# A change to a kernel

A Trainium2 kernel in raw Bass. Each change is traced through the code before it is run; then its result is given, and at the end why.

## The inputs

From the reference program:

~~~python
D_MODEL = 1024
BATCH = 1
SEQ = 512
DEPTH = 1
D_MIX = D_MODEL
ATT_WIDTH = D_MIX // 2
HGRN_WIDTH = D_MIX - ATT_WIDTH
ATT_HEADS = 4
ATT_VDIM = ATT_WIDTH // ATT_HEADS
ATT_QKDIM = ATT_VDIM // 2
HGRN_HEADS = 4
HGRN_VDIM = HGRN_WIDTH // HGRN_HEADS
HGRN_EXPAND = 128
HGRN_FDIM = HGRN_HEADS * HGRN_EXPAND
N_GROUPS = 4
EXPERTS_PER_GROUP = 8
TOP_K = 2
D_EXPERT = 512
ROPE_THETA = 10000.0
NORM_EPS = 1e-6
SUBLN_EPS = 1e-5
Q_BLOCK = 128
CHUNK = 64
IN_COLS = 3 * ATT_WIDTH + 3 * HGRN_FDIM + 2 * HGRN_WIDTH
kernel_name = 'hymba_diffattn_hgrn2_hmoe_encoder'
_drawn_inputs = setup_inputs
def setup_inputs(seed: int = 0) -> dict:
    key = jax.random.key(seed)
    ks = jax.random.split(key, 20)
    f32 = jnp.float32
    nrm = lambda k, shp, s: jax.random.normal(k, shp, f32) * s
    L, D, G, E, F = DEPTH, D_MODEL, N_GROUPS, EXPERTS_PER_GROUP, D_EXPERT
    return {
        'x': nrm(ks[0], (BATCH, SEQ, D), 1.0),
        'w_in': nrm(ks[1], (L, D, IN_COLS), D ** -0.5),
        'w_out': nrm(ks[2], (L, D_MIX, D), D_MIX ** -0.5),
        'g_mix': 1.0 + nrm(ks[3], (L, D), 0.02),
        'lam_params': nrm(ks[4], (L, 4, ATT_QKDIM), 0.1),
        'subln_g': 1.0 + nrm(ks[5], (L, ATT_VDIM), 0.02),
        'hgrn_gnorm_g': 1.0 + nrm(ks[6], (L, HGRN_VDIM), 0.02),
        'hgrn_lb': nrm(ks[7], (2, L + 1, HGRN_FDIM), 0.1),
        'g_ffn': 1.0 + nrm(ks[8], (L, D), 0.02),
        'w_gr': nrm(ks[9], (L, D, G), D ** -0.5),
        'b_gr': nrm(ks[10], (L, G), 0.01),
        'w_er': nrm(ks[11], (L, G, D, E), D ** -0.5),
        'b_er': nrm(ks[12], (L, G, E), 0.01),
        'w_gate': nrm(ks[13], (L, G, E, D, F), D ** -0.5),
        'w_up': nrm(ks[14], (L, G, E, D, F), D ** -0.5),
        'w_down': nrm(ks[15], (L, G, E, F, D), F ** -0.5),
        'g_final': 1.0 + nrm(ks[16], (D,), 0.02),
    }
def setup_inputs(seed=0):
    import zlib
    import numpy as np
    out = dict(_drawn_inputs(seed))
    spreads = {}
    factors = {'lam_params': 91.472,
     'subln_g': 8.564,
     'hgrn_gnorm_g': 12.247,
     'hgrn_lb': 6.718,
     'b_gr': 24.059,
     'b_er': 19.931,
     'g_final': 23.401,
     'g_ffn': 5.352}
    for name, (base, spread) in spreads.items():
        noise = np.random.default_rng([zlib.crc32(name.encode()), seed]).standard_normal(out[name].shape)
        drawn = base * np.exp(spread * noise) if base else spread * noise
        out[name] = __import__('jax').numpy.asarray(drawn.astype(out[name].dtype))
    for name, factor in factors.items():
        out[name] = (out[name] * factor).astype(out[name].dtype)
    return out
~~~

## The kernel

This version passes the check below. Parts that the changes do not touch are left out, as marked.

~~~python
from contextlib import ExitStack
import concourse.bass as bass
import numpy as np
from concourse import mybir
ALU = mybir.AluOpType
ACT = mybir.ActivationFunctionType
F32 = mybir.dt.float32
I32 = mybir.dt.int32
X = mybir.AxisListType.X
P = 128
T = 512
D = 1024
NT = T // P
NK = D // P
H = 4
HD = 128
QD = 64
SLICES = 8
NG, NE, NX = 4, 8, 32
F = 512
# ... lines 21 to 30 left out
def small_constants():
# ... lines 32 to 36 left out
    named = {
        "ident": np.eye(P),
# ... lines 39 to 43 left out
        "key4": every(np.arange(NG, 0, -1)),
# ... lines 45 to 51 left out
    at, n = {}, 0
    for name, a in named.items():
        at[name] = (n, a.shape[1])
        n += a.shape[1]
    return np.concatenate([np.asarray(a, np.float32) for a in named.values()], 1), at
# ... lines 57 to 69 left out
    return both(sums), both(picks)
def slot_rows():
    token = np.arange(T).reshape(NT, P).T
    rows = np.zeros((P, NT, 2, 4), np.int32)
    rows[..., 0] = token[:, :, None]
    rows[..., 1] = 2 * token[:, :, None] + np.arange(2)
# ... lines 76 to 86 stand in the diff
    scratch_t = nc.dram_tensor("slot_table", [TABW * CAP, 4], I32, kind="Internal").ap()
    scratch_y = nc.dram_tensor("pair_rows", [2 * T, D], F32, kind="Internal").ap()
    w_in = a["w_in"][0].rearrange("(k p) (s h c) -> k p s h c", p=P, s=SLICES, h=H)
    w_out = a["w_out"][0].rearrange("(k p) n -> p k n", p=P)
    w_gate = a["w_gate"][0].rearrange("g e (p k) f -> (g e) p (k f)", p=P)
    w_up = a["w_up"][0].rearrange("g e (p k) f -> (g e) p (k f)", p=P)
    w_down = a["w_down"][0].rearrange("g e (p k) d -> (g e) p (k d)", p=P)
    x_tiles = a["x"][0].rearrange("(j p) d -> p j d", p=P)
    out_tiles = out[0].rearrange("(j p) d -> p j d", p=P)
    ctx = ExitStack()
    with ctx:
        KB = 1024
        base = (nc.sbuf_base + 31) // 32 * 32
        end = nc.sbuf_usable_end - base
        def region(start, stop):
            cursor = [start]
            def place(name, shape, dt=F32):
                size = 4 * int(np.prod(shape))
                at = cursor[0]
                cursor[0] += (size + 31) // 32 * 32
                assert cursor[0] <= stop, (name, cursor[0], stop)
                return nc.alloc_sbuf_tensor_at(name, [P, *shape], dt, offset=base + at)
            return place
        x_sb = region(0, 16 * KB)("x_sb", [NT, D])
        mixer_x = region(0, 16 * KB)
        decay = mixer_x("decay", [2, 8, P])
        ke = mixer_x("ke", [2, 7, P])
        hT = region(16 * KB, 32 * KB)("hT", [NK, T])
        WE = 3 * NK * F
        ring_at = region(32 * KB, 128 * KB)
        ring = [ring_at(f"ring{p}", [WE]) for p in range(2)]
        front0 = region(32 * KB, 80 * KB)
# ... lines 119 to 125 left out
        kend = front0("kend", [2, P])
        state = front0("state", [P])
        front1 = region(80 * KB, 128 * KB)
        w_sb = front1("w_sb", [NK * SLICES * P])
        qk = front1("qk", [NT, 2 * HD])
# ... lines 131 to 136 stand in the diff
        g_ffn = keep("g_ffn_sb", [D])
        g_fin = keep("g_fin_sb", [D])
        cols = keep("cols", [NK + 2])
        lam = keep("lam", [8])
        stat = keep("stat", [64])
        br = keep("br", [NG + NX])
# ... lines 143 to 150 left out
        shared = 128 * KB + sum(
            (4 * n + 31) // 32 * 32 for n in
            (sum(n for _, n in const_at.values()), D, D, NK + 2, 8, 64, NG + NX, TABW * 4, NT * 8, NT * 2,
             MAXB - NX + 1, 2, 2, 2, 8))
        front2 = region(shared, end)
        catT = front2("catT", [2 * H, T])
        qe = front2("qe", [3, 8, P])
        x2_pad = front2("x2_pad", [KB])
        lb1 = x2_pad[:, :].rearrange("p (d n) -> p d n", d=2)
        sg = front2("sg", [NT, 4, P])
        lb = front2("lb", [2, H * HD])
# ... lines 162 to 164 left out
        square = front2("square", [D])
# ... lines 166 to 170 left out
        route_at = region(shared + 32 * KB, end)
        x2 = region(shared + 16 * KB, shared + 32 * KB)("x2", [NT, D])
        moe = region(shared, shared + 32 * KB)
        xg = [moe(f"xg{p}", [D]) for p in range(2)]
        xT = [moe(f"xT{p}", [NK, CAP]) for p in range(2)]
# ... lines 176 to 178 left out
        ysb = [moe(f"ysb{p}", [D]) for p in range(2)]
        wr = region(shared, shared + 16 * KB)
        logit = route_at("logit", [NT, NG + NX])
# ... lines 182 to 189 left out
        ps = ctx.enter_context(nc.psum_tensor("ps", [P, 8, 512], F32))
# ... lines 191 to 193 left out
        ident, before, ones = cc("ident"), cc("before"), cc("ones")
        router = wr("router", [NK, NG + NX])
        def sem(name):
            return ctx.enter_context(nc.semaphore(name))
        const_in = sem("const_in")
        x_in = sem("x_in")
# ... lines 200 to 206 stand in the diff
        slots_out = sem("slots_out")
        tab_in = sem("tab_in")
        gate_in = [sem(f"gate_in{p}") for p in range(2)]
        up_in = [sem(f"up_in{p}") for p in range(2)]
        down_in = [sem(f"down_in{p}") for p in range(2)]
        gathered = [sem(f"gathered{p}") for p in range(2)]
# ... lines 213 to 218 left out
        x_rstd = sem("x_rstd")
# ... lines 220 to 224 left out
        p0_left = sem("p0_left")
        p1_left = sem("p1_left")
        roped = sem("roped")
        gated = sem("gated")
        logged = sem("logged")
        taken = sem("taken")
        turned_ps = sem("turned_ps")
# ... lines 232 to 237 left out
        att_pv = sem("att_pv")
# ... lines 239 to 248 left out
        chunk_ps = sem("chunk_ps")
        chunk_o = sem("chunk_o")
        chunk_s = sem("chunk_s")
        head_sq = sem("head_sq")
        head_rstd = sem("head_rstd")
        head_norm = sem("head_norm")
# ... lines 255 to 260 stand in the diff
        f_normed = sem("f_normed")
        f_turned = sem("f_turned")
        f_turned_sb = sem("f_turned_sb")
        logits_ps = sem("logits_ps")
        route = sem("route")
        route_exp = sem("route_exp")
        ranked = sem("ranked")
        routed = sem("routed")
        idx_ready = sem("idx_ready")
        sidx_ready = sem("sidx_ready")
# ... lines 271 to 275 left out
        hid_done = sem("hid_done")
# ... lines 277 to 286 left out
        block = ctx.enter_context(nc.Block())
        N_CONST = 10
        STEPS = 8
        chunk_of = lambda i: i if i < NT else 2 * NT - 1 - i
        s_before = lambda i: i - (i > NT - 1)
# ... lines 292 to 297 stand in the diff
            for j in range(NT):
                sp.dma_start(x_sb[:, j, :], x_tiles[:, j, :]).then_inc(x_in, 16)
            sp.dma_start(cst[:, :], a["c_small"]).then_inc(const_in, 16)
            sp.dma_start(cols[:, 0:NK], a["g_mix"][0].rearrange("(k p) -> p k", p=P),
                         allow_slow_non_contiguous=True).then_inc(const_in, 16)
            sp.dma_start(cols[:, NK:NK + 1], a["subln_g"][0].rearrange("(p o) -> p o", o=1),
                         allow_slow_non_contiguous=True).then_inc(const_in, 16)
            sp.dma_start(cols[:, NK + 1:NK + 2], a["hgrn_gnorm_g"][0].rearrange("(p o) -> p o", o=1),
                         allow_slow_non_contiguous=True).then_inc(const_in, 16)
            def load_head(h, n):
                for k in range(NK):
                    at = (2 * k + n) * 4 * P
                    sp.dma_start(w_sb[:, at:at + 4 * P].rearrange("p (s c) -> p s c", s=4),
# ... lines 311 to 314 left out
            for d in range(2):
                for r, to in ((0, lb[:, d, :]), (1, lb1[:, d, :])):
                    sp.dma_start(to, a["hgrn_lb"][d, r:r + 1, :].to_broadcast([P, H * HD])).then_inc(const_in, 16)
            sp.dma_start(br[:, 0:NG], a["b_gr"].to_broadcast([P, NG])).then_inc(const_in, 16)
# ... lines 319 to 321 left out
            sp.dma_start(br[:, NG:], a["b_er"].rearrange("l g e -> l (g e)").to_broadcast([P, NX])).then_inc(tables_in, 16)
            sp.dma_start(g_ffn[:, :], a["g_ffn"].to_broadcast([P, D])).then_inc(tables_in, 16)
            sp.dma_start(g_fin[:, :], a["g_final"].rearrange("(o n) -> o n", o=1).to_broadcast([P, D])).then_inc(tables_in, 16)
            sp.dma_start(rows[:, :, :, :].rearrange("p a b c -> p (a b c)"), a["c_rows"]).then_inc(tables_in, 16)
            sp.dma_start(scratch_t, a["c_empty"]).then_inc(table_clear, 16)
            with sp.Fori(1, H) as h:
                for n in range(2):
# ... lines 329 to 339 stand in the diff
            def load_down(p, e):
                sp.dma_start(ring[p][:, 2 * NK * F:], w_down[e]).then_inc(down_in[p], 16)
            load_in(0, 0)
            load_down(0, 0)
            sp.wait_ge(mixed, 2 * NT)
            sp.dma_start(router[:, :, 0:NG], a["w_gr"][0].rearrange("(k p) g -> p k g", p=P)).then_inc(router_in, 16)
            for g in range(NG):
                sp.dma_start(router[:, :, NG + g * NE:NG + (g + 1) * NE],
                             a["w_er"][0, g].rearrange("(k p) e -> p k e", p=P)).then_inc(router_in, 16)
            load_in(1, 1)
            load_down(1, 1)
            for j in range(NT):
                sp.wait_ge(f_normed, j + 1)
                sp.dma_start(scratch_h[j * P:(j + 1) * P, :], x2[:, j, :]).then_inc(rows_out, 16)
            sp.wait_ge(slots_out, 2 * NT * 16)
            by_slot = scratch_t.rearrange("(b s) w -> s b w", s=CAP)
            for half in range(2):
                sp.dma_start(tab[half * CAP:(half + 1) * CAP, :, :], by_slot).then_inc(tab_in, 16)
# ... lines 358 to 365 left out
            sp.wait_ge(routed, 1)
# ... lines 367 to 376 left out
            for j in range(NT):
                sp.wait_ge(l_out, j + 1)
                sp.dma_start(out_tiles[:, j, :], x_sb[:, j, :]).then_inc(stored, 16)
            sp.wait_ge(stored, NT * 16)
        @block.gpsimd
        def _(pool):
            def rsqrt(dst, src):
                return pool.tensor_tensor(dst, src, cc("power")[:, 0:dst.shape[-1]], ALU.pow)
            pool.wait_ge(const_in, N_CONST * 16)
            pool.wait_ge(x_sq, NT)
            pool.tensor_scalar(stat[:, 4:8], stat[:, 0:4], 1.0 / D, 1e-6, ALU.mult, ALU.add).then_inc(x_rstd, 1)
# ... lines 388 to 401 stand in the diff
                    kT = turned[:, 3 + d, c * P:(c + 1) * P]
                    pool.wait_ge(decayed, h * STEPS + i + 1)
                    if i >= 2:
                        pool.wait_ge(pairs_ps, h * STEPS + i - 1)
                        pool.wait_ge(kend_ps, h * STEPS + i - 1)
                    pool.tensor_tensor(ke[:, b, :, :], decay[:, b, 1:8, :], kT.unsqueeze(1).to_broadcast([P, 7, P]),
# ... lines 408 to 417 stand in the diff
                pool.tensor_scalar(stat[:, 40 + j:41 + j], stat[:, 36 + j:37 + j], 1.0 / D, 1e-6, ALU.mult, ALU.add).then_inc(f_rstd, 1)
                pool.wait_ge(f_rstd, 2 * j + 1)
                rsqrt(stat[:, 44 + j:45 + j], stat[:, 40 + j:41 + j]).then_inc(f_rstd, 1)
            pool.wait_ge(table_clear, 16)
            pool.wait_ge(routed, 1)
            for j in range(NT):
                for c in range(2):
                    pool.indirect_dma_start(scratch_t, bass.IndirectOffsetOnAxis(ap=pos[:, j, c:c + 1], axis=0),
                                            rows[:, j, c, :], None).then_inc(slots_out, 16)
            pool.wait_ge(tab_in, 32)
# ... lines 428 to 434 stand in the diff
                b = 2 * t + p
                pool.wait_ge(xT_ps, b + 1)
                gather(b + PREF, p)
# ... lines 438 to 444 stand in the diff
                                        ysb[p][0:CAP, :], None, bounds_check=2 * T - 1,
                                        oob_is_err=False).then_inc(scattered[p], 16)
            gather(0, 0)
            gather(1, 1)
            for p in range(2):
# ... lines 450 to 462 left out
            for j in range(NT):
                pool.wait_ge(l_sq, j + 1)
                pool.tensor_scalar(stat[:, 52 + j:53 + j], stat[:, 48 + j:49 + j], 1.0 / D, 1e-6, ALU.mult, ALU.add).then_inc(l_rstd, 1)
                pool.wait_ge(l_rstd, 2 * j + 1)
                rsqrt(stat[:, 56 + j:57 + j], stat[:, 52 + j:53 + j]).then_inc(l_rstd, 1)
        R = {}
        @block.vector
        def _(dve):
# ... lines 471 to 480 left out
            dve.tensor_reduce(lam[:, 0:2], square[:, 256:384].rearrange("p (a c) -> p a c", a=2), X, ALU.add).then_inc(prep, 1)
            dve.tensor_tensor(lb[:, :, :].rearrange("p a b -> p (a b)"), x2_pad[:, :],
                              lb[:, :, :].rearrange("p a b -> p (a b)"), ALU.subtract).then_inc(prep, 1)
            dve.wait_ge(lb_exp, 2)
            dve.tensor_scalar(lb[:, :, :], lb[:, :, :], 1.0, None, ALU.add).then_inc(prep, 1)
# ... lines 486 to 489 left out
            dve.tensor_scalar(lam[:, 4:5], lam[:, 5:6], -LAMBDA_INIT, None, ALU.add).then_inc(prep, 1)
            dve.tensor_scalar(cols[:, NK:NK + 1], cols[:, NK:NK + 1], 1.0 - LAMBDA_INIT, None, ALU.mult).then_inc(prep, 1)
            dve.wait_ge(prep, 8)
            dve.wait_ge(tables_in, 8 * 16)
            def leave_piece(g, q):
                n, j = q // NT, q % NT
                if n == 0:
# ... lines 497 to 502 left out
                    dve.wait_ge(p0_left, g * 2 * NT + 2 * (j + 1))
                    if not isinstance(g, int) and j == 0:
                        dve.wait_ge(turned_ps, g * 5 - 3)
# ... lines 506 to 512 left out
                    dve.tensor_tensor(xo, xo, turn[:, :, :], ALU.add).then_inc(roped, 1)
# ... lines 514 to 516 left out
                dve.wait_ge(p1_left, g * 3 * NT + 3 * (j + 1))
                dve.tensor_scalar(sg[:, j, :, :], sg[:, j, :, :], 1.0, None, ALU.add).then_inc(gated, 1)
                dve.wait_ge(gated, g0 + 1)
                dve.reciprocal(sg[:, j, :, :], sg[:, j, :, :]).then_inc(gated, 1)
                dve.wait_ge(gated, g0 + 2)
                dve.tensor_scalar(kk, kk, -1.0, 1.0, ALU.mult, ALU.add).then_inc(gated, 1)
                dve.tensor_tensor(sg[:, j, 0, :], sg[:, j, 0, :], vq[:, j, P:], ALU.mult).then_inc(gated, 1)
                dve.wait_ge(gated, g0 + 3)
                cols_h = slice(0, P) if isinstance(g, int) else bass.ds(g * P, P)
                dve.tensor_tensor(lbk[:, :, :], lb[:, :, cols_h], kk, ALU.mult).then_inc(gated, 1)
                dve.tensor_tensor(sg[:, j, 3, :], sg[:, j, 3, :], ig[:, j, P:], ALU.mult).then_inc(gated, 1)
                dve.wait_ge(gated, g0 + 5)
                dve.tensor_tensor(kk, kk, lbk[:, :, :], ALU.subtract).then_inc(gated, 1)
            def head(h, ahead):
# ... lines 531 to 536 stand in the diff
                    dve.tensor_reduce(mx, ps[:, 2:4, :], X, ALU.max).then_inc(att_steps, 1)
                    dve.wait_ge(att_steps, n + 1)
                    dve.tensor_scalar(nb(j), mx, -SCALE, None, ALU.mult).then_inc(att_steps, 1)
                    dve.wait_ge(att_exp, h * 2 * NT + 2 * j + 2)
                    dve.reciprocal(rl(j), al(j)).then_inc(att_steps, 1)
                    dve.wait_ge(att_steps, n + 3)
                    dve.tensor_scalar(ratio, al(j)[:, 0:1], rl(j)[:, 1:2], lam[:, 4:5], ALU.mult, ALU.mult).then_inc(att_steps, 1)
                    dve.wait_ge(att_steps, n + 4)
                    dve.scalar_tensor_tensor(probs[:, j % 2, 0, :], probs[:, j % 2, 1, :], ratio, probs[:, j % 2, 0, :],
                                             ALU.mult, ALU.add).then_inc(att_steps, 1)
# ... lines 547 to 551 left out
                for i in range(STEPS):
# ... lines 553 to 561 left out
                    dve.tensor_reduce(pairs_sb[:, i % 2, :], picked[:, :, :].rearrange("p l t -> p t l"), X, ALU.add).then_inc(pairs_left, 1)
# ... lines 563 to 570 left out
                dve.tensor_tensor(sq[:, 0:4, :], oa[:, :, :], oa[:, :, :], ALU.mult).then_inc(head_sq, 1)
                dve.tensor_tensor(sq[:, 4:8, :], oh[:, :, :], oh[:, :, :], ALU.mult).then_inc(head_sq, 1)
                dve.wait_ge(head_sq, h * 4 + 2)
                dve.tensor_reduce(stat[:, 12:16], sq[:, 0:4, :], X, ALU.add).then_inc(head_sq, 1)
                dve.tensor_reduce(stat[:, 16:20], sq[:, 4:8, :], X, ALU.add).then_inc(head_sq, 1)
                leave_slot(NT + STEPS - 1)
                dve.wait_ge(head_rstd, h * 3 + 3)
                dve.tensor_tensor(oa[:, :, :], oa[:, :, :], stat[:, 28:32].unsqueeze(2).to_broadcast([P, NT, P]),
                                  ALU.mult).then_inc(head_norm, 1)
                dve.tensor_tensor(oh[:, :, :], oh[:, :, :], stat[:, 32:36].unsqueeze(2).to_broadcast([P, NT, P]),
                                  ALU.mult).then_inc(head_norm, 1)
                dve.wait_ge(taken, h * 3 + 3)
                dve.wait_ge(head_norm, h * 3 + 2)
                dve.tensor_tensor(oh[:, :, :], oh[:, :, :], gate_now[:, :, :], ALU.mult).then_inc(head_norm, 1)
                leave_slot(NT + STEPS)
            def leave_att(h, j):
                if j == 0:
                    dve.wait_ge(head_turned, h * 2)
                dve.wait_ge(att_pv, h * NT + j + 1)
                dve.tensor_scalar(oa[:, j, :], ps[:, 6 + j % 2, 0:P], rl(j)[:, 0:1], None, ALU.mult).then_inc(att_o, 1)
            def scale_q(h, i):
# ... lines 592 to 594 left out
                if i >= 3:
                    dve.wait_ge(chunk_ps, h * STEPS + i - 2)
# ... lines 597 to 601 left out
            def leave_chunk(h, i):
                d, c = i // NT, chunk_of(i)
                dve.wait_ge(chunk_ps, h * STEPS + i + 1)
                if d == 0:
                    dve.tensor_copy(oh[:, c, :], ps[:, 7, 0:P]).then_inc(chunk_o, 1)
                else:
                    dve.wait_ge(chunk_o, h * STEPS + i)
                    dve.tensor_tensor(oh[:, c, :], oh[:, c, :], ps[:, 7, 0:P], ALU.add).then_inc(chunk_o, 1)
# ... lines 610 to 612 left out
                    if i:
                        dve.wait_ge(chunk_s, h * 6 + s_before(i))
                    dve.tensor_copy(state[:, :], ps[:, 7, P:2 * P]).then_inc(chunk_s, 1)
                else:
                    dve.wait_ge(dec_kept, h * STEPS + i + 1)
# ... lines 618 to 639 stand in the diff
                ins.then_inc(route, 1)
                dve.wait_ge(route, count[0])
                if name:
# ... lines 643 to 650 stand in the diff
            gd = r_a[:, 0:NT * NG].rearrange("p (j g) -> p j g", j=NT)
            go = r_b[:, 0:NT * NG].rearrange("p (j g) -> p j g", j=NT)
            gmax, kmax, psum_g, m1, m2 = (rs[:, n:n + NT] for n in (0, 4, 8, 12, 24))
            dlt, x12, pg, w1, w2 = (rs[:, n:n + NT] for n in (16, 20, 28, 32, 36))
            step(dve.tensor_reduce(gmax, lg, X, ALU.max))
            step(dve.tensor_tensor(gd, lg, bt(t4(gmax), NT, NG), ALU.subtract), "gdiff")
# ... lines 657 to 661 left out
            first_of(go, lg, gmax, "key4", NG)
            by_group = slot[:, :, :].rearrange("p j (g e) -> p j g e", g=NG)
            for g in range(NG):
# ... lines 665 to 667 left out
            step(dve.tensor_tensor(es, by_group[:, :, 0, :], by_group[:, :, 1, :], ALU.add))
            step(dve.tensor_tensor(es, es, by_group[:, :, 2, :], ALU.add))
            step(dve.tensor_tensor(es, es, by_group[:, :, 3, :], ALU.add))
# ... lines 671 to 674 left out
            step(dve.scalar_tensor_tensor(es, o1, NEG, es, ALU.mult, ALU.add))
# ... lines 676 to 678 left out
            for c, o in ((0, o1), (1, o2)):
                for g in range(NG):
                    step(dve.tensor_tensor(po[:, c, :, g * NE:(g + 1) * NE], o, bt(go[:, :, g:g + 1], NT, NE), ALU.mult))
            step(dve.tensor_tensor(member[:, :, :], po[:, 0, :, :], po[:, 1, :, :], ALU.add), "member")
            dve.wait_ge(route_exp, 2)
            step(dve.tensor_reduce(psum_g, gd, X, ALU.add))
            step(dve.reciprocal(pg, psum_g))
            step(dve.tensor_scalar(w1, x12, 1.0, None, ALU.add))
# ... lines 687 to 692 left out
            dve.wait_ge(ranked, 1)
# ... lines 694 to 699 left out
            step(dve.tensor_reduce(nx, w7, X, ALU.add))
            ww = wide[:, :].rearrange("p (e j) -> p e j", j=NX)
            step(dve.tensor_tensor(ww, bt(nx.unsqueeze(1), NX, NX), cc("le").rearrange("p (e j) -> p e j", j=NX), ALU.mult))
            step(dve.tensor_reduce(oend, ww, X, ALU.add))
            step(dve.tensor_tensor(jump, oend, nx, ALU.subtract))
            step(dve.scalar_tensor_tensor(jump, jump, float(CAP), cc("jump0"), ALU.mult, ALU.add))
# ... lines 706 to 708 left out
            step(dve.tensor_tensor(slot[:, :, :], slot[:, :, :], bt(cc("base").unsqueeze(1), NT, NX), ALU.add))
            step(dve.tensor_tensor(slot[:, :, :], slot[:, :, :], big, ALU.add))
            for c in range(2):
                step(dve.tensor_tensor(big, po[:, c, :, :], slot[:, :, :], ALU.mult))
                step(dve.tensor_reduce(rs[:, 40 + 4 * c:44 + 4 * c], big, X, ALU.add))
                step(dve.tensor_copy(pos[:, :, c:c + 1].rearrange("p j o -> p (j o)"), rs[:, 40 + 4 * c:44 + 4 * c]))
            nov = MAXB - NX
            wo = wide[:, 0:nov * NX].rearrange("p (j e) -> p j e", e=NX)
            step(dve.tensor_tensor(wo, bt(cc("jj").unsqueeze(2), nov, NX), bt(oend.unsqueeze(1), nov, NX), ALU.is_ge))
            step(dve.tensor_reduce(rs[:, 64:64 + nov], wo, X, ALU.add))
            step(dve.tensor_scalar(rs[:, 64:64 + nov], rs[:, 64:64 + nov], float(NX - 1), None, ALU.min))
            step(dve.tensor_copy(eid[:, 0:nov], rs[:, 64:64 + nov]))
            dve.tensor_copy(eid[:, nov:nov + 1], oend[:, NX - 1:NX]).then_inc(routed, 1)
            dve.wait_ge(tab_in, 32)
            def expert(t, p, first):
# ... lines 724 to 727 left out
                dve.scalar_tensor_tensor(hid[p][CAP:P, :], ps[CAP:P, 2 + p, :], wslot[CAP:P, p, :], sl[p][CAP:P, :],
                                         ALU.mult, ALU.mult).then_inc(hid_done, 1)
# ... lines 730 to 738 left out
            dve.wait_ge(routed, 1)
# ... lines 740 to 744 left out
            for j in range(NT):
                dve.wait_ge(y_in, NT * 16)
                dve.tensor_tensor(x_sb[:, j, :], x_sb[:, j, :], y_pairs[:, j, 0, :], ALU.add).then_inc(summed, 1)
                dve.wait_ge(summed, 2 * j + 1)
                dve.tensor_tensor(x_sb[:, j, :], x_sb[:, j, :], y_pairs[:, j, 1, :], ALU.add).then_inc(summed, 1)
            for j in range(NT):
                dve.wait_ge(l_rstd, 2 * j + 2)
                dve.scalar_tensor_tensor(x_sb[:, j, :], x_sb[:, j, :], stat[:, 56 + j:57 + j], g_fin[:, :],
                                         ALU.mult, ALU.mult).then_inc(l_out, 1)
        @block.scalar
        def _(act):
            for j in range(NT):
# ... lines 757 to 759 left out
                act.activation(catT[:, 0:2, :].rearrange("p a b -> p (a b)"), x_sb[:, j, :], ACT.Square,
                               accum_out=stat[:, j:j + 1]).then_inc(x_sq, 1)
            act.wait_ge(x_rstd, 2)
            for j in range(NT):
                act.activation(x_sb[:, j, :], x_sb[:, j, :], ACT.Copy, scale=stat[:, 8 + j:9 + j]).then_inc(x_normed, 1)
# ... lines 765 to 768 left out
            for k in range(NK):
                act.wait_ge(x_turned, k + 1)
                ins = act.activation(hT[:, k, :], ps[:, k % 2, :], ACT.Copy, scale=cols[:, k:k + 1])
                ins.then_inc(head_done if k == NK - 1 else hT_ready, 1)
            def leave_piece(g, q):
                n, j = q // NT, q % NT
                bank = ps[:, j % 2, :]
                act.wait_ge(projected, g * 2 * NT + q + 1)
                if n == 0:
                    if not isinstance(g, int) and j == 0:
                        act.wait_ge(taken, g * 3 - 2)
                        act.wait_ge(turned_ps, g * 5)
                    act.activation(vq[:, j, :], bank[:, 256:512], ACT.Copy).then_inc(p0_left, 1)
                    act.activation(sg[:, j, 0, :], bank[:, 384:512], ACT.Exp, scale=-1.0).then_inc(p0_left, 1)
                    return
                if not isinstance(g, int) and j == 0:
                    act.wait_ge(taken, g * 3)
                    act.wait_ge(logged, g)
                act.activation(sg[:, j, 1:3, :], bank[:, 0:256], ACT.Exp, scale=-1.0).then_inc(p1_left, 1)
                act.activation(sg[:, j, 3, :], bank[:, 384:512], ACT.Exp, scale=-1.0).then_inc(p1_left, 1)
                act.activation(ig[:, j, :], bank[:, 256:512], ACT.Copy).then_inc(p1_left, 1)
            def head(h, ahead):
                def leave_slot(s):
                    for q in pieces_of[s] if ahead else ():
                        leave_piece(h + 1, q)
                def leave_turn(n):
                    act.wait_ge(turned_ps, h * 5 + n + 1)
                    act.activation(turned[:, n, :], ps[:, 4 + n % 4, :], ACT.Copy).then_inc(turned_sb, 1)
# ... lines 797 to 802 left out
                for j in range(NT):
# ... lines 804 to 815 left out
                    if j >= 2:
                        act.wait_ge(att_pv, h * NT + j - 1)
                    act.activation(probsT[:, j % 2, :], ps[:, 4 + j % 2, :], ACT.Copy).then_inc(probsT_sb, 1)
# ... lines 819 to 828 left out
                for i in range(STEPS):
# ... lines 830 to 832 left out
                    if i >= 2:
                        act.wait_ge(chunk_ps, h * STEPS + i - 1)
                    act.activation(kend[:, i % 2, :], ps[:, 6, 0:P], ACT.Copy).then_inc(kend_left, 1)
# ... lines 836 to 838 left out
                at = (lambda o: slice(h + o, h + o + 1)) if isinstance(h, int) else (lambda o: bass.ds(h + o, 1))
                act.activation(catT[:, at(0), :].rearrange("p a t -> p (a t)"), ps[:, 6, :], ACT.Copy,
                               scale=cols[:, NK:NK + 1]).then_inc(cat_a, 1)
                act.wait_ge(head_turned, h * 2 + 2)
                act.activation(catT[:, at(H), :].rearrange("p a t -> p (a t)"), ps[:, 7, :], ACT.Copy,
                               scale=cols[:, NK + 1:NK + 2]).then_inc(head_done, 1)
            for q in range(2 * NT):
                leave_piece(0, q)
# ... lines 847 to 860 stand in the diff
            act.activation(rs[:, 20:24], rs[:, 16:20], ACT.Exp).then_inc(route_exp, 1)
            def leave_xT(b, p):
                act.wait_ge(xT_ps, b + 1)
                act.activation(xT[p][:, :, :].rearrange("p k s -> p (k s)"), ps[:, p, :], ACT.Copy).then_inc(xT_sb, 1)
            def expert(t, p, first):
# ... lines 866 to 870 left out
                act.activation(hidT[p][:, :, :].rearrange("p k s -> p (k s)"), ps[:, 4 + p, 0:NF * CAP], ACT.Copy).then_inc(hidT_sb, 1)
# ... lines 872 to 874 left out
                act.activation(ysb[p][0:CAP, 0:F], ps[0:CAP, 6 + p, :], ACT.Copy).then_inc(y_lo, 1)
# ... lines 876 to 886 left out
            for j in range(NT):
# ... lines 888 to 890 left out
                act.activation(ring[1][:, 0:D], x_sb[:, j, :], ACT.Square, accum_out=stat[:, 48 + j:49 + j]).then_inc(l_sq, 1)
        @block.tensor
        def _(pe):
            pe.wait_ge(const_in, N_CONST * 16)
            for k in range(NK):
# ... lines 896 to 899 left out
                for j in range(NT):
                    ins = pe.transpose(ps[:, k % 2, j * P:(j + 1) * P], x_sb[:, j, k * P:(k + 1) * P], ident)
                ins.then_inc(x_turned, 1)
            def part(g, u):
                q = u // 2
                n, j = q // NT, q % NT
                if u % 2 == 0:
                    if j == 0:
                        pe.wait_ge(w_landed[n], g * NK * 16 + NK * 16)
                    if n == 0 and j < 2:
                        if not isinstance(g, int):
                            pe.wait_ge(p1_left, g * 3 * NT + 3 * (j - 1))
                    elif n == 0 or j < 2:
                        pe.wait_ge(roped, g * 4 * NT + 4 * (j - 1 + NT * n))
                    else:
                        pe.wait_ge(p1_left, g * 3 * NT + 3 * (j - 1))
                for k in range(u % 2 * NK // 2, (u % 2 + 1) * NK // 2):
                    ins = pe.matmul(ps[:, j % 2, :], hT[:, k, j * P:(j + 1) * P],
# ... lines 918 to 927 stand in the diff
                        ins = pe.transpose(ps[:, 4 + n % 4, j * P:(j + 1) * P], src, ident)
                    ins.then_inc(turned_ps, 1)
                def values(j):
                    pe.wait_ge(probsT_sb, h * NT + j + 1)
                    pe.wait_ge(taken, h * 3 + 1)
# ... lines 933 to 937 left out
                    ins.then_inc(att_pv, 1)
# ... lines 939 to 942 left out
                for j in range(NT):
# ... lines 944 to 950 left out
                    if j == 0:
                        pe.wait_ge(gated, h * 7 * NT + 7 * NT)
# ... lines 953 to 961 left out
                    for c in range(NT):
                        ins = pe.transpose(ps[:, 4 + j % 2, c * P:(c + 1) * P], probs[:, j % 2, 0, c * P:(c + 1) * P], ident)
# ... lines 964 to 977 left out
                def chunk(i):
# ... lines 979 to 981 left out
                    if i == 0:
                        pe.wait_ge(att_o, h * NT + NT)
                        pe.wait_ge(taken, h * 3 + 2)
# ... lines 985 to 993 left out
                    ins.then_inc(chunk_ps, 1)
                decay_sums(0)
                values(NT - 1)
                for i in range(STEPS):
# ... lines 998 to 1018 left out
                    pe.transpose(ps[:, 6, 0:P], ke[:, i % 2, 6, :], ident).then_inc(kend_ps, 1)
# ... lines 1020 to 1023 left out
                for n, src in enumerate((oa, oh)):
                    pe.wait_ge(head_norm, h * 3 + (1 if n == 0 else 3))
                    for j in range(NT):
                        ins = pe.transpose(ps[:, 6 + n, j * P:(j + 1) * P], src[:, j, :], ident)
                    ins.then_inc(head_turned, 1)
            pe.wait_ge(head_done, 1)
            for u in range(4 * NT):
                part(0, u)
            with pe.Fori(0, H - 1) as h:
                head(h, True)
# ... lines 1034 to 1061 stand in the diff
                    ins = pe.matmul(ps[:, 3, j * NX:(j + 1) * NX], before if i == j else ones, member[:, i, :],
# ... lines 1063 to 1069 stand in the diff
                ins.then_inc(xT_ps, 1)
            def expert(t, p, first):
                b = 2 * t + p
                pe.wait_ge(xT_sb, b + 1)
                pe.wait_ge(gate_in[p], 16 * t + 16)
                pe.wait_ge(up_in[p], 16 * t + 16)
                for k in range(NK):
                    for n in range(2):
                        ins = pe.matmul(ps[n * CAP:(n + 1) * CAP, 2 + p, :], xT[p][:, k, :],
# ... lines 1079 to 1085 stand in the diff
                ins.then_inc(hidT_ps, 1)
                pe.wait_ge(hidT_sb, b + 1)
                pe.wait_ge(down_in[p], 16 * t + 16)
                if not first:
                    pe.wait_ge(y_lo, b - 1)
                    pe.wait_ge(y_hi, b - 1)
                for k in range(NF):
                    for n in range(2):
                        at = 2 * NK * F + k * D + n * 512
                        ins = pe.matmul(ps[n * CAP:(n + 1) * CAP, 6 + p, :], hidT[p][:, k, :], ring[p][:, at:at + 512],
# ... lines 1096 to 1103 left out
            pe.wait_ge(routed, 1)
# ... lines 1105 to 1109 left out
_INS = ["x", "w_in", "w_out", "g_mix", "lam_params", "subln_g", "hgrn_gnorm_g", "hgrn_lb", "g_ffn",
        "w_gr", "b_gr", "w_er", "b_er", "w_gate", "w_up", "w_down", "g_final"]
def kernel(**inputs):
# ... lines 1113 to 1122 left out
    out = nc.dram_tensor("out_0", (1, T, D), F32, kind="ExternalOutput").ap()
# ... lines 1124 to 1126 left out
~~~

## The check

Each version is built for the chip and then run in the instruction-level simulator with its race detector on. The run must end, and the outputs must be finite and agree with the reference within bounds. A version can fail by a data race, a semaphore race, a deadlock, NaN or inf, wrong values, a read of memory that it has not written, or a refusal by the build. The simulator fills memory that was never written with NaN and refuses most reads of bytes that still belong to an earlier tile. The race detector takes semaphore waits and drains, with what follows from them, as order. Queue order serves between TensorE's matmuls and transposes, except in the row-tile case below; on another engine it does not order a compute instruction's write after an earlier compute instruction's read, whatever the distance. It also counts as data races, when nothing orders them, two engines on one PSUM bank and 32-partition quadrant, reads included; two matmuls from different row tiles of one tiling mode into one bank and quadrant; and two Pool instructions in which different Q7 cores both read or both write the same 16 partitions, the cores being counted from each operand's start partition. A wait on an engine's compute instruction covers its earlier compute instructions. Most reads of SBUF or PSUM bytes last written under another tensor's name are refused, padding included.

## Change 1, to the kernel above

~~~diff
--- before.py
+++ after.py
@@ -76,11 +76,11 @@
     empty = np.zeros((TABW * CAP, 4), np.int32)
     empty[:, 1] = NOPAIR
     return rows.reshape(P, -1), empty
-def wait_apart(eng, held, n, sem, value):
-    if not isinstance(value, int):
-        value = eng.to_reg(value)
+def wait_apart(eng, held, n, *waits):
+    waits = [(sem, v if isinstance(v, int) else eng.to_reg(v)) for sem, v in waits]
     eng.wait_ge(held, n)
-    eng.wait_ge(sem, value)
+    for sem, v in waits:
+        eng.wait_ge(sem, v)
 def encoder_block(nc, a, out):
     const_at = small_constants()[1]
     scratch_h = nc.dram_tensor("normed_rows", [T, D], F32, kind="Internal").ap()
@@ -131,6 +131,7 @@
         vq = front1("vq", [NT, 2 * HD])
         ig = front1("ig", [NT, 2 * HD])
         lng = front1("lng", [NT, 2, P])
+        x_part = region(80 * KB + 4 * NK * SLICES * P, 128 * KB)("x_part", [NT - 1, D])
         y_pairs = region(32 * KB, 64 * KB)("y_pairs", [NT, 2, D])
         keep = region(128 * KB, end)
         cst = keep("cst", [sum(n for _, n in const_at.values())])
@@ -200,7 +201,7 @@
         x_again = sem("x_again")
         tables_in = sem("tables_in")
         w_landed = [sem(f"w_landed{n}") for n in range(2)]
-        wout_in = sem("wout_in")
+        wout_in = [sem(f"wout_in{n}") for n in range(2)]
         router_in = sem("router_in")
         table_clear = sem("table_clear")
         rows_out = sem("rows_out")
@@ -255,6 +256,8 @@
         head_turned = sem("head_turned")
         cat_a = sem("cat_a")
         mixed = sem("mixed")
+        mixed_part = sem("mixed_part")
+        part_added = sem("part_added")
         residual = sem("residual")
         f_sq = sem("f_sq")
         f_rstd = sem("f_rstd")
@@ -292,6 +295,12 @@
         LAST = (NT - 1, 2 * NT - 1)
         PARTS = (2, 2, 2, 2, 1, 1, 1, 1, 1, 1, 1, 1, 0)
         parts_of = [range(sum(PARTS[:s]), sum(PARTS[:s + 1])) for s in range(len(PARTS))]
+        LAST_PARTS = (0, 2, 2, 2, 1, 1, 1, 1, 1, 1, 1, 1, 2)
+        last_parts_of = [range(sum(LAST_PARTS[:s]), sum(LAST_PARTS[:s + 1])) for s in range(len(PARTS))]
+        last_pieces_of = [[u // 2 for u in r if u % 2] for r in last_parts_of]
+        EARLY = [k for k in range(2 * H) if k % H < H - 1]
+        LATE = [k for k in range(2 * H) if k % H == H - 1]
+        part_x = lambda j: x_part[:, j, :] if j < NT - 1 else x2_pad[:, :]
         pieces_of = [[u // 2 for u in r if u % 2] for r in parts_of]
         @block.sync
         def _(sp):
@@ -329,11 +338,14 @@
                     sp.wait_ge(projected, h * 8 - 4 + 4 * n)
                     load_head(h, n)
             sp.wait_ge(projected, H * 8)
-            sp.dma_start(w_sb[:, :].rearrange("p (k n) -> p k n", k=NK), w_out).then_inc(wout_in, 16)
+            for k in EARLY + LATE:
+                sp.dma_start(w_sb[:, k * D:(k + 1) * D], w_out[:, k, :]).then_inc(wout_in[k in LATE], 16)
+            sp.wait_ge(turned_ps, 5 * H - 3)
+            sp.wait_ge(taken, 3 * H)
+            for j in range(NT):
+                sp.dma_start(part_x(j), x_tiles[:, j, :]).then_inc(x_again, 16)
             sp.wait_ge(head_done, H + 1)
             sp.wait_ge(cat_a, H)
-            for j in range(NT):
-                sp.dma_start(x_sb[:, j, :], x_tiles[:, j, :]).then_inc(x_again, 16)
             def load_in(p, e):
                 sp.dma_start(ring[p][:, 0:NK * F], w_gate[e]).then_inc(gate_in[p], 16)
                 sp.dma_start(ring[p][:, NK * F:2 * NK * F], w_up[e]).then_inc(up_in[p], 16)
@@ -388,14 +400,11 @@
             pool.wait_ge(x_rstd, 1)
             rsqrt(stat[:, 8:12], stat[:, 4:8]).then_inc(x_rstd, 1)
             with pool.Fori(0, H) as h:
-                pool.wait_ge(att_pv, h * NT)
-                pool.wait_ge(p0_left, h * 2 * NT + 2 * NT)
+                wait_apart(pool, x_rstd, 2, (att_pv, h * NT), (p0_left, h * 2 * NT + 2 * NT))
                 pool.tensor_copy(va_now[:, :, :], vq[:, :, 0:P]).then_inc(taken, 1)
-                pool.wait_ge(chunk_ps, h * STEPS)
-                pool.wait_ge(p1_left, h * 3 * NT + 3 * NT)
+                wait_apart(pool, x_rstd, 2, (chunk_ps, h * STEPS), (p1_left, h * 3 * NT + 3 * NT))
                 pool.tensor_copy(hi_now[:, :, :], ig[:, :, 0:P]).then_inc(taken, 1)
-                pool.wait_ge(head_norm, h * 3)
-                pool.wait_ge(gated, h * 7 * NT + 7 * NT)
+                wait_apart(pool, x_rstd, 2, (head_norm, h * 3), (gated, h * 7 * NT + 7 * NT))
                 pool.tensor_copy(gate_now[:, :, :], sg[:, :, 3, :]).then_inc(taken, 1)
                 for i in range(STEPS):
                     d, c, b = i // NT, chunk_of(i), i % 2
@@ -408,10 +417,10 @@
                                        ALU.mult).then_inc(k_scaled, 1)
                     last = P - 1 if d == 0 else 0
                     pool.tensor_copy(dec[:, i:i + 1], decay[:, b, 0, last:last + 1]).then_inc(dec_kept, 1)
-                wait_apart(pool, x_rstd, 2, head_sq, h * 4 + 4)
+                wait_apart(pool, x_rstd, 2, (head_sq, h * 4 + 4))
                 pool.tensor_scalar(stat[:, 20:24], stat[:, 12:16], 1.0 / HD, 1e-5, ALU.mult, ALU.add).then_inc(head_rstd, 1)
                 pool.tensor_scalar(stat[:, 24:28], stat[:, 16:20], 1.0 / HD, 1e-6, ALU.mult, ALU.add).then_inc(head_rstd, 1)
-                wait_apart(pool, x_rstd, 2, head_rstd, h * 3 + 2)
+                wait_apart(pool, x_rstd, 2, (head_rstd, h * 3 + 2))
                 rsqrt(stat[:, 28:36], stat[:, 20:28]).then_inc(head_rstd, 1)
             for j in range(NT):
                 pool.wait_ge(f_sq, j + 1)
@@ -428,7 +437,7 @@
             pool.wait_ge(rows_out, NT * 16)
             def gather(b, p):
                 pool.tensor_copy(idx_g[0:CAP, p, :], tab[0:CAP, b, 0:1]).then_inc(idx_ready, 1)
-                wait_apart(pool, routed, 1, idx_ready, b + 1)
+                wait_apart(pool, routed, 1, (idx_ready, b + 1))
                 pool.indirect_dma_start(xg[p][0:CAP, :], None, scratch_h,
                                         bass.IndirectOffsetOnAxis(ap=idx_g[0:CAP, p, :], axis=0)).then_inc(gathered[p], 16)
             def scatter(t, p, first):
@@ -438,7 +447,7 @@
                 if not first:
                     pool.wait_ge(scattered[p], 16 * t)
                 pool.tensor_copy(idx_s[0:CAP, p, :], tab[0:CAP, b, 1:2]).then_inc(sidx_ready, 1)
-                wait_apart(pool, routed, 1, sidx_ready, b + 1)
+                wait_apart(pool, routed, 1, (sidx_ready, b + 1))
                 pool.wait_ge(y_lo, b + 1)
                 pool.wait_ge(y_hi, b + 1)
                 pool.indirect_dma_start(scratch_y, bass.IndirectOffsetOnAxis(ap=idx_s[0:CAP, p, :], axis=0),
@@ -531,6 +540,11 @@
                 def leave_slot(s):
                     for q in pieces_of[s] if ahead else ():
                         leave_piece(h + 1, q)
+                    for q in () if ahead else last_pieces_of[s]:
+                        xs = part_x(q // 2)[:, q % 2 * 512:(q % 2 + 1) * 512]
+                        dve.wait_ge(x_again, NT * 16)
+                        dve.wait_ge(mixed_part, q + 1)
+                        dve.tensor_tensor(xs, xs, ps[:, q % 2, :], ALU.add).then_inc(part_added, 1)
                 for j in range(NT):
                     n = h * 5 * NT + 5 * j
                     dve.wait_ge(scored, h * NT + j + 1)
@@ -618,22 +632,24 @@
                     dve.wait_ge(chunk_s, h * 6 + s_before(i))
                     dve.scalar_tensor_tensor(state[:, :], state[:, :], dec[:, i:i + 1], ps[:, 7, P:2 * P],
                                              ALU.mult, ALU.add).then_inc(chunk_s, 1)
+            def norm_rows(j):
+                dve.wait_ge(residual, j + 1)
+                dve.wait_ge(f_rstd, 2 * j + 2)
+                dve.scalar_tensor_tensor(x2[:, j, :], x_sb[:, j, :], stat[:, 44 + j:45 + j], g_ffn[:, :],
+                                         ALU.mult, ALU.mult).then_inc(f_normed, 1)
             for q in range(2 * NT):
                 leave_piece(0, q)
             with dve.Fori(0, H - 1) as h:
                 head(h, True)
             head(H - 1, False)
             for j in range(NT):
-                for n in range(2):
-                    dve.wait_ge(x_again, NT * 16)
-                    dve.wait_ge(mixed, 2 * j + n + 1)
-                    xs = x_sb[:, j, n * 512:(n + 1) * 512]
-                    dve.tensor_tensor(xs, xs, ps[:, 2 * j + n, :], ALU.add).then_inc(residual, 1)
-            for j in range(NT):
-                dve.wait_ge(residual, 2 * j + 2)
-                dve.wait_ge(f_rstd, 2 * j + 2)
-                dve.scalar_tensor_tensor(x2[:, j, :], x_sb[:, j, :], stat[:, 44 + j:45 + j], g_ffn[:, :],
-                                         ALU.mult, ALU.mult).then_inc(f_normed, 1)
+                dve.wait_ge(part_added, 2 * NT)
+                dve.wait_ge(mixed, 2 * j + 2)
+                dve.tensor_tensor(x_sb[:, j, :], part_x(j), ps[:, 2 * j:2 * j + 2, :].rearrange("p a b -> p (a b)"),
+                                  ALU.add).then_inc(residual, 1)
+                if j:
+                    norm_rows(j - 1)
+            norm_rows(NT - 1)
             count = [0]
             def step(ins, name=None):
                 count[0] += 1
@@ -643,8 +659,8 @@
                     assert R.setdefault(name, count[0]) == count[0], (name, count[0])
             bt = lambda ap, *s: ap.to_broadcast([P, *s])
             t4 = lambda ap: ap.unsqueeze(2)
-            dve.wait_ge(logits_ps, 1)
-            step(dve.tensor_tensor(logit[:, :, :], ps[:, 2, 0:NT * (NG + NX)].rearrange("p (j n) -> p j n", j=NT),
+            dve.wait_ge(logits_ps, NT)
+            step(dve.tensor_tensor(logit[:, :, :], ps[:, 0:2 * NT:2, 0:NG + NX],
                                    bt(br[:, :].unsqueeze(1), NT, NG + NX), ALU.add))
             lg = logit[:, :, 0:NG]
             le_ = logit[:, :, NG:]
@@ -847,14 +863,19 @@
             with act.Fori(0, H - 1) as h:
                 head(h, True)
             head(H - 1, False)
-            for j in range(NT):
-                act.wait_ge(residual, 2 * j + 2)
+            def leave_normed(j):
+                for n in range(2):
+                    act.wait_ge(f_turned, 2 * j + n + 1)
+                    act.activation(hT[:, 4 * n:4 * n + 4, j * P:(j + 1) * P],
+                                   ps[:, 2 * j + n, :].rearrange("p (k t) -> p k t", k=4), ACT.Copy).then_inc(f_turned_sb, 1)
+            for j in range(NT):
+                act.wait_ge(residual, j + 1)
                 if j:
                     act.wait_ge(f_sq, j)
                 act.activation(square[:, :], x_sb[:, j, :], ACT.Square, accum_out=stat[:, 36 + j:37 + j]).then_inc(f_sq, 1)
-            for k in range(NK):
-                act.wait_ge(f_turned, k + 1)
-                act.activation(hT[:, k, :], ps[:, k % 2, :], ACT.Copy).then_inc(f_turned_sb, 1)
+                if j:
+                    leave_normed(j - 1)
+            leave_normed(NT - 1)
             act.wait_ge(route, R["gdiff"])
             act.activation(r_a[:, 0:NT * NG], r_a[:, 0:NT * NG], ACT.Exp).then_inc(route_exp, 1)
             act.wait_ge(route, R["ediff"])
@@ -918,10 +939,27 @@
                                     w_sb[:, (2 * k + n) * 512:(2 * k + n + 1) * 512], start=k == 0, stop=k == NK - 1)
                 if u % 2:
                     ins.then_inc(projected, 1)
+            def mix(q, bank, chunks, start, stop):
+                for k in chunks:
+                    at = k * D + q % 2 * 512
+                    ins = pe.matmul(ps[:, bank, :], catT[:, k, q // 2 * P:(q // 2 + 1) * P], w_sb[:, at:at + 512],
+                                    start=start and k == chunks[0], stop=stop and k == chunks[-1])
+                return ins
             def head(h, ahead):
                 def parts(s):
                     for u in parts_of[s] if ahead else ():
                         part(h + 1, u)
+                    for u in () if ahead else last_parts_of[s]:
+                        q = u // 2
+                        if u == 0:
+                            pe.wait_ge(wout_in[0], len(EARLY) * 16)
+                            pe.wait_ge(p1_left, H * 3 * NT)
+                            pe.wait_ge(cat_a, H - 1)
+                        if u % 2 == 0 and q >= 2:
+                            pe.wait_ge(part_added, q - 1)
+                        ins = mix(q, q % 2, EARLY[u % 2 * 3:u % 2 * 3 + 3], u % 2 == 0, u % 2 == 1)
+                        if u % 2:
+                            ins.then_inc(mixed_part, 1)
                 def turned_back(n):
                     for j in range(NT):
                         src = qk[:, j, n * P:(n + 1) * P] if n < 2 else sg[:, j, n - 2, :]
@@ -1034,28 +1072,28 @@
             head(H - 1, False)
             pe.wait_ge(head_done, H + 1)
             pe.wait_ge(cat_a, H)
-            pe.wait_ge(wout_in, 16)
-            wo = w_sb[:, :].rearrange("p (k n) -> p k n", k=NK)
-            for j in range(NT):
+            pe.wait_ge(wout_in[1], len(LATE) * 16)
+            pe.wait_ge(part_added, 2 * NT)
+            for q in range(2 * NT):
+                mix(q, q, LATE, True, True).then_inc(mixed, 1)
+            def logits(j):
+                pe.wait_ge(f_turned_sb, 2 * j + 2)
+                for k in range(NK):
+                    ins = pe.matmul(ps[:, 2 * j, 0:NG + NX], hT[:, k, j * P:(j + 1) * P],
+                                    router[:, k, :], start=k == 0, stop=k == NK - 1)
+                ins.then_inc(logits_ps, 1)
+            for j in range(NT):
+                pe.wait_ge(f_normed, j + 1)
                 for n in range(2):
-                    for k in range(NK):
-                        ins = pe.matmul(ps[:, 2 * j + n, :], catT[:, k, j * P:(j + 1) * P], wo[:, k, n * 512:(n + 1) * 512],
-                                        start=k == 0, stop=k == NK - 1)
-                    ins.then_inc(mixed, 1)
-            pe.wait_ge(f_normed, NT)
-            for k in range(NK):
-                if k >= 2:
-                    pe.wait_ge(f_turned_sb, k - 1)
-                for j in range(NT):
-                    ins = pe.transpose(ps[:, k % 2, j * P:(j + 1) * P], x2[:, j, k * P:(k + 1) * P], ident)
-                ins.then_inc(f_turned, 1)
-            pe.wait_ge(f_turned_sb, NK)
-            pe.wait_ge(router_in, (1 + NG) * 16)
-            for j in range(NT):
-                for k in range(NK):
-                    ins = pe.matmul(ps[:, 2, j * (NG + NX):(j + 1) * (NG + NX)], hT[:, k, j * P:(j + 1) * P],
-                                    router[:, k, :], start=k == 0, stop=k == NK - 1)
-            ins.then_inc(logits_ps, 1)
+                    for k in range(4):
+                        at = (4 * n + k) * P
+                        ins = pe.transpose(ps[:, 2 * j + n, k * P:(k + 1) * P], x2[:, j, at:at + P], ident)
+                    ins.then_inc(f_turned, 1)
+                if j == 1:
+                    pe.wait_ge(router_in, (1 + NG) * 16)
+                if j:
+                    logits(j - 1)
+            logits(NT - 1)
             pe.wait_ge(route, R["member"])
             for j in range(NT + 1):
                 for i in range(min(j + 1, NT)):
@@ -1063,7 +1101,7 @@
                                     start=i == 0, stop=i == min(j, NT - 1))
             ins.then_inc(ranked, 1)
             def turn_rows(b, p, t):
-                wait_apart(pe, ranked, 1, gathered[p], 16 * t + 16)
+                wait_apart(pe, ranked, 1, (gathered[p], 16 * t + 16))
                 for k in range(NK):
                     ins = pe.transpose(ps[:, p, k * CAP:(k + 1) * CAP],
                                        xg[p][0:CAP, :].rearrange("s (f k) -> s k f", k=NK)[:, k, :], ident[0:CAP, 0:CAP])
@@ -1079,7 +1117,7 @@
                                         ring[p][:, (n * NK + k) * F:(n * NK + k + 1) * F], start=k == 0, stop=k == NK - 1)
                 ins.then_inc(gate_up, 1)
                 turn_rows(b + 1, 1 - p, t + p)
-                wait_apart(pe, ranked, 1, hid_done, b + 1)
+                wait_apart(pe, ranked, 1, (hid_done, b + 1))
                 for k in range(NF):
                     ins = pe.transpose(ps[:, 4 + p, k * CAP:(k + 1) * CAP],
                                        hid[p][CAP:P, :].rearrange("s (f k) -> s k f", k=NF)[:, k, :], ident[CAP:P, CAP:P])
~~~

### Trace

1. Hunks in order.
- `wait_apart` takes several (semaphore, value) pairs and puts the values that are not Python ints in registers before waiting.
- New `x_part`, `[3, 1024]` F32, at 112 KB inside `region(..., 128 * KB)`.
- `wout_in` becomes two semaphores. `mixed_part` and `part_added` are new.
- `LAST_PARTS`, `last_pieces_of`, `EARLY`, `LATE` and `part_x` are new.
- SP: w_out is loaded in eight pieces, and the x reload moves earlier, into `part_x(j)` instead of `x_sb`.
- Pool: three wait pairs per head go through `wait_apart`. Other callers change form only.
- DVE: the last head's slots add `ps[:, q % 2, :]` into `part_x`. The residual is now one add per j into `x_sb`, with `norm_rows(j - 1)` interleaved. The logits are read from banks 0, 2, 4, 6.
- ACT: `leave_normed(j)` copies banks 2j and 2j+1 into `hT`.
- PE: `mix` runs EARLY chunks in the last head and LATE chunks after it. Transposes and logits are done per j.

2. `wait_apart`. The Pool call `wait_apart(pool, x_rstd, 2, (att_pv, h * NT), (p0_left, ...))` waits for 2 on `x_rstd`, which the two Pool instructions before the loop raise, and then for the same two values as before. The calls in `gather`, `scatter`, `turn_rows` and the expert pass one pair each, with unchanged values. Nothing is lost.

3. w_out. `EARLY` = [0,1,2,4,5,6] and `LATE` = [3,7]. `wout_in[k in LATE]` gives index 0 six increments of 16 = 96, and index 1 two = 32. PE waits for `len(EARLY) * 16` = 96 and `len(LATE) * 16` = 32. Both are full totals, so no partial DMA completion can satisfy them. The destination `w_sb[:, k*D:(k+1)*D]` matches `at = k * D + q % 2 * 512`. SP issues the loads after `projected` reaches 32, when every projection matmul has read the old `w_sb`.

4. Does the x reload overwrite live data when it starts? front1 is `w_sb` at 80–112 KB, then `qk` 112–116, `vq` 116–120, `ig` 120–124, `lng` 124–128. `x_part` fills 112–124. SP waits for `turned_ps` 17. In head 3 the transposes n=0 and n=1, which read `qk`, give 16 and 17, so `qk` is finished. `taken` 12 covers the last Pool copies of `vq` and `ig`. Its third copy waited for `gated` 4·7·4 = 112, behind the DVE reads of the other halves. `x2_pad` was last used as `lb1` in the preparation, long before. The start is ordered.

5. Can the slots of the last head block? `LAST_PARTS` sums to 0+6+8+2 = 16. Pieces 0, 1, 2 fall in slots 1, 2, 3. Pieces 3 to 6 end at slots 5, 7, 9, 11, and piece 7 is in slot 12. PE at q=2 waits for `part_added` 1, which frees bank 0. At q=5 it needs 4, and at q=7 it needs 6. DVE at piece q waits for `mixed_part` q+1. DVE's first piece needs `x_again` 64, for which SP needs `turned_ps` 17 and `taken` 12. Pool's copies need `att_pv` 12, `chunk_ps` 24, `head_norm` 9 and `gated` 112, all met before slot 1. No cycle shows. PE's exact call of `parts(12)` is in left-out lines.

6. Is `catT` chunk 6 written when u=1 reads it? PE waits for `cat_a` H−1 = 3, which covers chunks 0 to 2, while chunk 6 is raised on `head_done`. ACT's copy of chunk 6 ends its head 2, ahead of the head 3 copies such as `turned` and `probsT`. A PE wait on one of those covers it. The exact wait before slot 1 is left out, so this stays a small open point. Chunks 3 and 7 wait for `head_done` 5 and `cat_a` 4, which are the full counts.

7. The sums. Each EARLY group has start at u even (`start and k == chunks[0]`) and stop at u odd, in one bank with no other group open. LATE groups use banks 0 to 7 with start and stop. `part_added` 8 precedes them, so banks 0 and 1 are free. DVE's add takes one SBUF and one PSUM tensor, which is legal for VectorE.

8. Who overwrites `x_part` next, and is that ordered after its last read? The ring is `ring_at = region(32 * KB, 128 * KB)` with `WE` = 3·8·512 = 12288 words = 48 KB. `ring[0]` is 32–80 KB and `ring[1]` is 80–128 KB. `load_down(p, e)` writes `ring[p][:, 2 * NK * F:]`, from word 8192, or byte 32 KB. For p=1 that is 112–128 KB, which contains all of `x_part`.
 SP's order is: `sp.wait_ge(mixed, 2 * NT)`, the router loads, `load_in(1, 1)`, `load_down(1, 1)`, and only then `sp.wait_ge(f_normed, j + 1)`. The DMA is therefore gated by `mixed` 8 alone.

9. The readers. DVE runs `dve.tensor_tensor(x_sb[:, j, :], part_x(j), ps[...], ALU.add).then_inc(residual, 1)` after `part_added` 8 and `mixed` 2j+2. For j=0 it needs `mixed` 2, for j=1 it needs 4, for j=2 it needs 6. Does `mixed` 8 imply any of these adds? PE raises all eight in `for q in range(2 * NT): mix(q, q, LATE, True, True).then_inc(mixed, 1)`, with no wait on `residual` inside. Its last DVE wait is `part_added` 8, which comes before the first residual add in DVE's queue. `router_in` and the ring 0 loads bring SP no later DVE event. No path leads from the adds of j = 0, 1, 2 to the issue of `load_down(1, 1)`.
 In the old text these adds read `x_sb` at 0–16 KB, which the ring does not touch. The `mixed` wait was enough for `w_sb` and `catT`, but it does not cover the new reader.

10. Could real time hide it? Between adds DVE also runs `norm_rows(j - 1)`, which waits for ACT's square and Pool's rsqrt, so the read of j=2 may come after `mixed` 8. The down load sits behind five router loads and two 2 MB loads, but the Trainium skill states that DMAs are not ordered with each other by queue. The race detector accepts only semaphore order, and here there is none. The DMA write and the DVE reads of 112–124 KB are unordered on every schedule.

11. The rest, briefly. `norm_rows(3)` writes `x2[:, 3, :]`, the bytes of `x2_pad`, after `residual` 4, so that reuse is ordered. PE transposes into banks 2j and 2j+1 after `f_normed` j+1, behind the add that read them. `logits(j)` overwrites bank 2j after `f_turned_sb` 2j+2. DVE waits for `logits_ps` 4 before the strided read. `router` is waited for at j=1, before `logits(0)`. These close.

12. Weighing. The EARLY/LATE counts, bank reuse and slot order hold, apart from the small open point of step 6. The certain fault is step 9: `load_down(1, 1)` rewrites `x_part` with only `mixed` 8 before it, while DVE still has `part_x(0..2)` to read. The expected result is a reported data race in SBUF between that DMA write and the residual adds.

Verdict before the run: it fails with a data race (chance of passing: 4 in 100).

### Result

The version failed with a data race.

~~~text
RaceCondition: Single-core race (core 0)
WRITE(ring1_54) without proper synchronization with prior op READ(x_part_69) which is DVE instruction #501, but this WRITE is only synchronized with DVE instructions through #500. The current op is SDMA packets on HWDGE queue of SP (qSPDynamicHW) engines 0,1,2,3,4,5,6,7,8,9,10,11,12,13,14,15 (#109 on engine 0).
Prior Instruction I-1570 : DVE TensorTensor wait:S[mixed]>=2 out=[dt.float32@x_sb_49_set:[[4096, 128], [1, 1024]]] in=[dt.float32@x_part_69_set:[[3072, 128], [1, 1024]], dt.float32@ps_set:[[4096, 128], [1, 1024]]] op=AluOpType.add  update:S[residual]++1
Current Instruction I-286 :  SP DMACopy out=[dt.float32@ring1_54_set+8192:[[12288, 128], [1, 4096]]] in=[dt.float32@in_w_down_set+524288:[[4096, 128], [1, 4096]]] queue=qSPDynamicHW mode=Copy oob_is_err=True cce_op=AluOpType.bypass single_packet=False ant_dge_precooked=True  update:S[down_in1]+=16
~~~

## Trying a fix

Step 9 found this fault. `WRITE(ring1_54)` at offset 8192 is `load_down(1, 1)`. DVE #501 is the j=0 residual add, waiting `mixed` 2; SP is synchronized only through #500. A repair needs `residual` 3 before that load: adds j=0..2 read `x_part`, while j=3 reads `x2_pad`.

~~~diff
--- before.py
+++ after.py
@@ -360,4 +360,5 @@
                              a["w_er"][0, g].rearrange("(k p) e -> p k e", p=P)).then_inc(router_in, 16)
             load_in(1, 1)
+            sp.wait_ge(residual, NT - 1)
             load_down(1, 1)
             for j in range(NT):
~~~

The third residual increment follows every DVE read of `x_part`, so the down load starts after them. `load_in(1, 1)` touches only the old `w_sb` bytes, which `mixed` 8 covers. Reaching `residual` 3 needs `norm_rows(0)` and `norm_rows(1 - 1)` only through ACT and Pool, and the router loads are already issued, so no cycle appears. The remaining risk is a later fault in the new transposes or logits that the first message hid. Chance of passing: 88 in 100.

The patched version passed the check.

The pass confirms that `residual` 3 orders the adds of j=0 to 2 before `load_down(1, 1)`; the patched version was not run on a chip. The patch cures the fault with no surplus count, since the j=3 add reads `x2_pad`, outside the ring. It gives up the overlap of that load with those adds, and the first row store, next in SP's queue, now waits as well. The try names one call twice: only `norm_rows(0)` stands before the third add in DVE's queue, and its wait on `f_rstd` is met through ACT and Pool. The printed code shows no second place to mend.

## Why change 1 failed

The deciding rule, that only semaphore waits and drains, with what follows from them, give this order, comes from the check. Before the change the residual adds read `x_sb` at 0 to 16 KB, outside the ring, so `mixed` 8 was enough. The Trainium skill's "Trainium Architecture — The Big Picture" calls unsynced access to the same memory a real hazard, so a chip could add weights of `w_down` in place of x and the EARLY sums that `x_part` holds by then.

The trace in hindsight. The forecast was right, and steps 8 and 9 decided it. Step 6 left the order of `catT` chunk 6 open and step 5 the call of `parts(12)`, both on left-out lines; the patched version keeps them and passed, which settles both for the check. Step 10's timing of the j=2 read is an estimate, not run. Its sentence that the race detector accepts only semaphore order is too narrow, since the check also takes drains; the printed code has no drain between these accesses, so the forecast stands.

To carry over. When data moves into a buffer that shares bytes with the destination of a later write, by DMA or by an engine, check that whatever orders that write covers the new accesses too, not only those for which it was placed.
